# A change to a kernel

A Trainium2 kernel in raw Bass. Each change is traced through the code before it is run; then its result is given, and at the end why.

## The inputs

From the reference program:

~~~python
D_MODEL = 1024
BATCH = 1
SEQ = 512
DEPTH = 1
N_GROUPS = 4
GROUP_WIDTH = D_MODEL // N_GROUPS
HEAD_DIM = 64
GROUP_HEADS = GROUP_WIDTH // HEAD_DIM
CONV_CH = GROUP_WIDTH
CONV_WIDTH = 3
NSA_HEADS = GROUP_HEADS
CMP_LEN = 32
CMP_STRIDE = 16
SLC_LEN = 64
N_SLC = 16
WINDOW = 512
CMP_HIDDEN = GROUP_WIDTH
MLA_HEADS = GROUP_HEADS
Q_LORA = 3 * GROUP_WIDTH // 4
KV_LORA = GROUP_WIDTH // 2
NOPE_DIM = HEAD_DIM
ROPE_DIM = HEAD_DIM // 2
V_DIM = HEAD_DIM
ROPE_THETA = 10000.0
SB_HEADS = GROUP_HEADS
N_BUCKETS = 32
MAX_DISTANCE = 128
D_FF = 4 * D_MODEL
Q_BLOCK = 128
EPS = 1e-6
A_SIZES = [CONV_CH] * 3
NSA_SIZES = [NSA_HEADS * HEAD_DIM] + [HEAD_DIM] * 6 + [3 * NSA_HEADS]
MLA_SIZES = [Q_LORA, KV_LORA, ROPE_DIM]
SB_SIZES = [SB_HEADS * HEAD_DIM] * 3
IN_SIZES = A_SIZES + NSA_SIZES + MLA_SIZES + SB_SIZES
IN_COLS = sum(IN_SIZES)
f32 = jnp.float32
MEM_LEN = 256
HG_HEADS = 4
HG_KEY_DIM = 128
HG_VAL_DIM = 128
HG_KW = HG_HEADS * HG_KEY_DIM
HG_CHUNK = 64
def setup_inputs(seed=0):
    out = dict(first_inputs(seed))
    for name, value in second_inputs(seed + 1).items():
        if name != "x":
            out[name + "_2"] = value
    return out
def setup_inputs(seed=0):
    import zlib
    import numpy as np
    out = dict(_drawn_inputs(seed))
    spreads = {}
    factors = {'conv_b': 6.658,
     'nsa_q_norm': 8.0,
     'nsa_k_norm': 8.0,
     'mla_q_a_norm': 7.111,
     'mla_kv_norm': 5.164,
     'mla_q_norm': 7.855,
     'mla_k_norm': 7.165,
     'out_norm_w': 3.592,
     'norm2_w': 3.543,
     'norm_mix_2': 8.0,
     'lower_bounds_2': 8.0,
     'hg_norm_2': 8.0,
     'attn_sink_2': 8.0,
     'norm_mem_2': 8.0,
     'norm_mem_kv_2': 8.0,
     'norm_ffn_2': 20.468,
     'conv_b_2': 56.433,
     'final_norm_2': 8.039}
    for name, (base, spread) in spreads.items():
        noise = np.random.default_rng([zlib.crc32(name.encode()), seed]).standard_normal(out[name].shape)
        drawn = base * np.exp(spread * noise) if base else spread * noise
        out[name] = __import__('jax').numpy.asarray(drawn.astype(out[name].dtype))
    for name, factor in factors.items():
        out[name] = (out[name] * factor).astype(out[name].dtype)
    return out
~~~

## The kernel

This version passes the check below. Parts that the changes do not touch are left out, as marked.

~~~python
import math
from contextlib import ExitStack
import numpy as np
import concourse.bass as bass
from concourse import mybir
ALU = mybir.AluOpType
ACT = mybir.ActivationFunctionType
AX_X = mybir.AxisListType.X
F32 = mybir.dt.float32
F32R = mybir.dt.float32r
I32 = mybir.dt.int32
U32 = mybir.dt.uint32
P = 128
S = 512
D = 1024
TT = S // P
KT = D // P
EPS = 1e-6
MASKED = -1e30
NO_KEY = 1e28
SLOTS = 3
SLOT = 2048
PAIRS = 2
PART = 1024
# ... lines 25 to 32 left out
def make_consts():
    parts = {}
# ... lines 35 to 38 left out
    row, col = np.arange(P)[:, None], np.arange(P)[None, :]
# ... lines 40 to 74 left out
    at, where = 0, {}
# ... lines 76 to 92 left out
def two_blocks(nc, A, out):
    consts, where, _ = make_consts()
    ctx = ExitStack()
    with ctx:
        def sb(name, cols, dt=F32):
            return ctx.enter_context(nc.sbuf_tensor(name, [P, cols], dt))
        def sem(name):
            return ctx.enter_context(nc.semaphore(name))
        SHARED = where["suffix"][0]
# ... lines 102 to 107 left out
        for names in (b1_names, b2_names):
            at = SHARED
# ... lines 110 to 119 left out
        col_at, at = {}, 0
# ... lines 121 to 123 left out
        def col(name, i=0, rows=slice(0, P)):
            return col_sb[rows, col_at[name] + i:col_at[name] + i + 1]
        ring = sb("ring", SLOTS * SLOT)
        res = sb("res", KT * S)
        w_high = sb("w_high", PAIRS * PART, F32R)
        w_low = sb("w_low", PAIRS * PART, F32R)
        with nc.sbuf_tensor("mem_high", [P, KT * S], F32) as mem_high, \
                nc.sbuf_tensor("mem_low", [P, KT * S], F32) as mem_low:
            pass
        act_high = sb("act_high", KT * S, F32R)
        act_low = sb("act_low", KT * S, F32R)
        with nc.sbuf_tensor("below_rel", [P, 22 * S], F32), nc.sbuf_tensor("rel_parts", [P, 2 * S], F32R) as rel_parts, \
# ... lines 136 to 141 stand in the diff
        rb = sb("rb", 2 * S)
        with nc.sbuf_tensor("last_high", [P, PART], F32R) as last_high, \
                nc.sbuf_tensor("last_low", [P, PART], F32R) as last_low:
            pass
        in_rb = sb("in_rb", S)
        prob = sb("prob", 2 * S)
        prob_t = sb("prob_t", 2 * S)
        small = sb("small", 64)
        level_keys = sb("level_keys", S)
        def tile(buf, i, w=S):
            return buf[:, i * w:(i + 1) * w]
        def xt(k):
            return tile(res, k)
        def nt(k):
            return tile(act_high, k), tile(act_low, k)
        def ar(i, n=1):
            return arena[:, i * S:(i + n) * S]
        bank = [ctx.enter_context(nc.psum_tensor(f"bank{i}", [P, S], F32)) for i in range(8)]
# ... lines 160 to 176 left out
        hidden_used = sem("hidden_used")
        part_high = sem("part_high")
        part_out = sem("part_out")
        w_rounded = sem("w_rounded")
        w_split = sem("w_split")
# ... lines 182 to 187 left out
        taken_dve = sem("taken_dve")
# ... lines 189 to 191 left out
        big_rb = sem("big_rb")
# ... lines 193 to 232 left out
        sb_c = sem("sb_c")
        sb_l = sem("sb_l")
        sb_t = sem("sb_t")
# ... lines 236 to 241 stand in the diff
            ins.then_inc(own[who][1], 1)
            eng.wait_ge(own[who][1], own[who][0])
        def cut(w, r0, rows, c0, cols):
# ... lines 245 to 247 left out
        loads, load_at = [], {}
# ... lines 249 to 302 left out
        def slot(name):
            s = load_at[name] % SLOTS
            return ring[:, s * SLOT:(s + 1) * SLOT]
# ... lines 306 to 311 left out
        def part_list(i):
# ... lines 313 to 317 left out
            for cols, c0, src, *base in loads[i]:
                k, c = src.shape[1], src.shape[2]
                at = base[0] if base else 0
                found.append((dst[:, at:at + k * cols].rearrange("p (k c) -> p k c", c=cols)[:, :, c0:c0 + c], src))
            return found
        parts_of = [3 if x[0][0] == "wq" else len(x) for x in loads]
# ... lines 324 to 329 stand in the diff
        def use_banks(*banks):
            turn_of["banks"], turn_of["next"] = banks, 0
        def plan(name, who, load_name=None, ends=False, in_bank=None):
            if in_bank is None:
                in_bank = turn_of["banks"][turn_of["next"] % len(turn_of["banks"])]
                turn_of["next"] += 1
            bank_at[name] = in_bank
            tile_before[name] = tile_in.get(in_bank)
            tile_in[in_bank] = name
            tile_at[name] = len(tiles)
            tiles.append((name, who))
            if ends:
# ... lines 342 to 351 stand in the diff
            for i in range(2):
                plan(f"{kind}{h}{i}", "dve")
        plan("cq0", "dve", in_bank=4)
# ... lines 355 to 465 left out
            plan(f"mx{m}", "dve")
        for m in range(8):
# ... lines 468 to 478 stand in the diff
        split("ka", "p12", 0)
        split("va", "p12", P)
        for n, first in (("qr", 0), ("z", 2), ("v", 6), ("g", 8)):
            for h in range(8 if n == "z" else 4):
                split(f"{n}{h}", f"p{first + h // 2}", (h % 2) * P)
        for m in range(8):
            for n in ("ga", "gr"):
                split(f"{n}{m}", f"{n}{m // 2}", (m % 2) * P)
# ... lines 487 to 496 stand in the diff
        def taken(eng, name):
            n = tile_at[name]
            who = tiles[n][1]
            eng.wait_ge(taken_act if who == "act" else taken_dve, count(who, n + 1))
# ... lines 501 to 504 left out
        def filled(eng, name):
            eng.wait_ge(tile_filled, tile_at[name] + 1)
            return bank[bank_at[name]]
# ... lines 508 to 535 stand in the diff
                    else:
                        filled(eng, last)
                nc.scalar.activation(part(w_high, name), raw_part(name), ACT.Copy).then_inc(w_rounded, 1)
                next_part["act"] += 1
        PHASE_ENDS = ("s_v1", "wd31", "gr7", "we21")
        def ahead(eng, name):
            i = min(w_part_at[name] + PAIRS, *(w_part_at[e] for e in PHASE_ENDS if w_part_at[e] >= w_part_at[name]))\
                if name not in PHASE_ENDS else w_part_at[name]
            round_weights(eng, part_names[i])
        def low_ahead(eng, name):
            i = w_part_at[name]
            split_on_dve(eng, min(i + PAIRS, *(w_part_at[e] for e in PHASE_ENDS if w_part_at[e] >= i), len(w_parts) - 1))
        def split_on_dve(eng, upto):
# ... lines 549 to 554 stand in the diff
                nc.vector.tensor_tensor(part(w_low, name), raw_part(name), part(w_high, name).bitcast(F32),
                                        ALU.subtract).then_inc(w_split, 1)
                next_part["dve"] += 1
        def split_weights(eng, upto):
            while next_part["pool"] <= w_part_at[upto]:
                i = next_part["pool"]
                name = part_names[i]
                eng.wait_ge(w_rounded, i + 1)
                nc.gpsimd.tensor_tensor(part(w_low, name), raw_part(name), part(w_high, name).bitcast(F32),
                                        ALU.subtract).then_inc(w_split, 1)
                next_part["pool"] += 1
        AB, AV, AQ, KCVC, KSKW, KS2, KW2 = 0, 2, 4, 6, 7, 8, 9
        SZ = 10
# ... lines 568 to 636 left out
        def norm_sums(eng, name):
# ... lines 638 to 642 left out
            for i, a in enumerate(src):
                r0 = a.shape[0]
                at = (2 * (u % 2) + i) * S
# ... lines 646 to 668 left out
        bigs, big_at, split_big_at = [], {}, {}
# ... lines 670 to 694 left out
        def fin_sums(eng, src, first=False, last=False):
            if first:
                taken(eng, "d2n0")
            for t in range(TT):
                ins = nc.tensor.matmul(bank[bank_at["d2n0"]][:, t:t + 1], src[:, t * P:(t + 1) * P], ones[:, 0:1],
# ... lines 700 to 702 left out
        def fin_turn(eng, half, t, ks):
# ... lines 704 to 708 left out
            for k in ks:
                eng.wait_ge(fin_gained, 4 * half + k + 1)
                ins = nc.tensor.transpose(b[:, k * P:(k + 1) * P], ar(8 + 4 * half + k)[:, t * P:(t + 1) * P], ident)
            if KT // 2 - 1 in ks:
                ins.then_inc(fin_mm, 1)
        def fin_factor(eng):
            eng.wait_ge(fin_ss, 1)
            link(eng, "act", nc.scalar.activation(token_rb, bank[bank_at["d2n0"]][:, 0:TT], ACT.Ln, bias=eps_col,
                                                  scale=1.0 / D))
            nc.scalar.activation(token_rb, token_rb, ACT.Exp, scale=-0.5).then_inc(fin_rb, 1)
        acc = ctx.enter_context(nc.sbuf_tensor("acc", [P, S], F32))
# ... lines 720 to 737 left out
        def big_sum(eng, name):
            b = big_at[name]
            w = bigs[b][3]
            for k in range(8):
# ... lines 742 to 744 left out
                if k == 0:
                    if b > 1:
                        eng.wait_ge(big_ss, b - 1)
                    nc.gpsimd.tensor_copy(acc[:, 0:w], s_k).then_inc(big_add, 1)
                else:
                    eng.wait_ge(big_add, n)
                    nc.gpsimd.tensor_tensor(acc[:, 0:w], acc[:, 0:w], s_k, ALU.add).then_inc(big_add, 1)
        def big_total(eng, name):
            b = big_at[name]
            w = bigs[b][3]
            eng.wait_ge(big_add, 8 * b + 8)
            nc.tensor.matmul(bank[BIG_BANK][:, 0:w], ones, acc[:, 0:w], start=True, stop=True).then_inc(big_ss, 1)
        def big_factor(eng, name):
# ... lines 758 to 760 left out
            link(eng, "act", nc.scalar.activation(rb[:, 0:w], bank[BIG_BANK][:, 0:w], ACT.Ln, bias=eps_col,
                                                  scale=1.0 / D))
            nc.scalar.activation(rb[:, 0:w], rb[:, 0:w], ACT.Exp, scale=-0.5).then_inc(big_rb, 1)
        def big_apply(eng, name):
            b = big_at[name]
            src, dst, gain, w = bigs[b]
            eng.wait_ge(big_rb, b + 1)
# ... lines 768 to 773 left out
        def mix_high_again(eng, k):
            eng.wait_ge(mix_tmp, k + 1)
            nt_free(eng, "va", k)
            nc.scalar.activation(nt(k)[0], ar(12 + k), ACT.Copy).then_inc(mix_high, 1)
        def mix_low_again(eng, k):
            high, low = nt(k)
            eng.wait_ge(mix_high, k + 1)
            nc.vector.tensor_tensor(low, ar(12 + k), high.bitcast(F32), ALU.subtract).then_inc(mix_low, 1)
        def gained_high(eng, name, k, last_tile=None):
            src, _, gain, _ = bigs[big_at[name]]
            if last_tile:
                nt_free(eng, last_tile, k)
            nc.scalar.activation(nt(k)[0], src(k), ACT.Copy, scale=col(gain, k)).then_inc(big_high, 1)
        def gained_low(eng, name, k):
            src, _, gain, _ = bigs[big_at[name]]
            high, low = nt(k)
# ... lines 790 to 796 stand in the diff
            else:
                eng.wait_ge(nt_read, 7 * LAST_TILES.index(name) + k + 1)
        def big_ready(eng, name, k):
            eng.wait_ge(big_out, 8 * big_at[name] + k + 1)
# ... lines 801 to 817 left out
        def part_round(eng, name):
            src, (high, _) = splits[split_src_at[name]]
            nc.scalar.activation(high, src, ACT.Copy).then_inc(part_high, 1)
        def part_rest(eng, name):
            src, (high, low) = splits[split_src_at[name]]
            eng.wait_ge(part_high, split_src_at[name] + 1)
            nc.vector.tensor_tensor(low, src, high.bitcast(F32), ALU.subtract).then_inc(part_out, 1)
        def in_parts(eng, name):
            eng.wait_ge(part_out, split_src_at[name] + 1)
        def round_hidden(eng, name, parts, n, before, up, ready=None, then=None):
            for k in range(n):
                if k >= 8:
                    eng.wait_ge(hidden_used, before + k - 7)
                else:
                    nt_free(eng, f"{up}{n - 1}", k)
                if ready:
                    eng.wait_ge(ready, k + 1)
                else:
                    taken(eng, f"{up}{k}")
                part_round(eng, f"{name}{k}")
                if k == 3 and then:
                    then()
# ... lines 840 to 845 stand in the diff
                for qt in range(TT):
                    for kind in ("cmp", "slc", "win"):
                        units.append((kind, h, qt))
# ... lines 849 to 923 left out
        SCALE = {"cmp": 64 ** -0.5, "slc": 64 ** -0.5, "win": 64 ** -0.5, "mla": 96 ** -0.5, "gqa": 64 ** -0.5,
# ... lines 925 to 929 left out
        def shift(eng, u):
            kind, h, qt = units[u]
            scale, w = SCALE[kind], width(u)
# ... lines 933 to 941 left out
            if kind in ("slc", "win"):
                add = strips[:, h * S + (TT - 1 - qt) * P:(h + 1) * S]
# ... lines 944 to 1042 left out
        def attend_pe(eng, u0, u1, ahead_by=3, between=None):
# ... lines 1044 to 1054 left out
        def attend_act(eng, u0, u1, pair_end, between=None):
# ... lines 1056 to 1068 left out
        def attend_dve_early(eng, u0, u1, between=None):
# ... lines 1070 to 1081 left out
        def attend_dve(eng, u0, u1, between=None):
# ... lines 1083 to 1099 left out
        ST_AT = [0, 512, 896, 1152]
# ... lines 1101 to 1166 left out
        QH, FG, VR, GR, QA = 0, 4, 12, 16, 20
# ... lines 1168 to 1176 left out
        low, one_low, low_e = cols2[:, 0:8], cols2[:, 8:16], cols2[:, 16:32]
# ... lines 1178 to 1180 left out
        padded = [ar(22, 3)[:, 520 * i:520 * i + S + 2] for i in range(2)]
        conv_c, conv_e = (ar(25), ar(26)), (ar(27), ar(28))
# ... lines 1183 to 1220 left out
        conv2_out = sem("conv2_out")
        conv2_silu = sem("conv2_silu")
# ... lines 1223 to 1501 left out
        by_tile("nffn", A["norm_ffn_2"][0])
        for j in range(3):
            rows_of("cw2", A["conv_w_2"][0, j].rearrange("(k p) -> k p", p=P), 22 * j)
        by_tile("cb2", A["conv_b_2"][0])
        by_tile("fin", A["final_norm_2"])
        gain_load = column_loads.pop(0)
        cw2 = cw2_sb[:, :].rearrange("p (a c) -> p a c", c=64)
# ... lines 1509 to 1540 left out
        def _(eng):
# ... lines 1542 to 1571 left out
            for k in range(8):
                eng.wait_ge(mem_sq, k // 2 + 1)
                a = acc[:, 0:256]
                ins = nc.gpsimd.tensor_tensor(a, a, mem_square(k), ALU.add) if k else \
# ... lines 1576 to 1578 left out
            ins.then_inc(mem_sum, 1)
# ... lines 1580 to 1591 left out
            eng.dma_start(pos_i.bitcast(I32), A["positions_2"].to_broadcast([P, S])).then_inc(pos_in, 16)
# ... lines 1593 to 1602 left out
            eng.dma_start(rb[:, :], A["consts"][:, c0:c0 + 2 * S]).then_inc(carry_in, 16)
# ... lines 1604 to 1612 left out
            eng.wait_ge(mem_k_stored, 16)
            eng.wait_ge(mem_v_stored, 64)
            eng.dma_start(ar(16, 4), mem_k_dram).then_inc(mem_back, 16)
# ... lines 1616 to 1621 stand in the diff
            def turn_input(k):
                eng.wait_ge(x_in[k // 4], 16)
                b = open_tile(eng, f"x{k}")
# ... lines 1625 to 1630 left out
            nc.tensor.transpose(bank[7][0:P, 0:KT], row_stage[0:KT, 0, :], ident[0:KT, 0:KT]).then_inc(cols_turned, 1)
            square_sum(eng, 0)
            square_sum(eng, 1)
# ... lines 1634 to 1640 stand in the diff
                    if big:
                        big_ready(eng, big, k)
                    if parts:
                        in_parts(eng, f"{parts}{k}")
                    if name == "qr0":
                        eng.wait_ge(mix_low, k + 1)
                    a_high, a_low = nt(k)
                    passes = ((high, a_high), (high, a_low), (low, a_high))
                    for n, (w, a) in enumerate(passes):
                        last = nc.tensor.matmul(b[0:rows, :], w[:, k, 0:rows], a, start=k == 0 and n == 0,
                                                stop=k == KT - 1 and n == 2)
                    if name in LAST_TILES and k < KT - 1:
                        last.then_inc(nt_read, 1)
                if KT - 1 in ks:
                    last.then_inc(tile_filled, 1)
# ... lines 1656 to 1671 left out
            def down(name, hidden_name, parts, n, between=None):
                banks = [open_tile(eng, f"{name}{m}") if m < 4 else bank[m] for m in range(KT)]
                def step(k, m):
                    (a_high, a_low), w = nt(k % 8), [part(x, f"{parts}{k}")[:, m, :] for x in (w_high, w_low)]
                    for p, (w_, a) in enumerate(((w[0], a_high), (w[0], a_low), (w[1], a_high))):
                        ins = nc.tensor.matmul(banks[m][:, :], w_, a, start=k == 0 and p == 0,
                                               stop=k == n - 1 and p == 2)
# ... lines 1679 to 1687 stand in the diff
                    step(n - 2, m)
                    step(n - 1, m).then_inc(tile_filled, 1)
                    if between:
# ... lines 1691 to 1958 left out
            def att_branch(m, k):
# ... lines 1960 to 1962 left out
                at = 256 * k + (m % 2) * P
                ins = nc.tensor.matmul(bank[bank_at[f"att{m}"]][:, :], slot(f"ba{m // 2}")[:, at:at + P], ar(QA + k),
# ... lines 1965 to 1982 left out
            def rec_branch(m, k):
# ... lines 1984 to 1987 left out
                at = 512 * k + (m % 4) * P
                ins = nc.tensor.matmul(bank[bank_at[f"rec{m}"]][:, :], slot(f"br{m // 4}")[:, at:at + P], ar(QH + k),
                                       start=k == 0, stop=k == 3)
                if k == 3:
                    ins.then_inc(tile_filled, 1)
# ... lines 1993 to 2004 left out
            for m in range(8):
                features(f"memq{m}", big="mem" if m == 0 else None)
                if m == 0:
                    big_total(eng, "mem")
            taken(eng, "memq7")
            eng.wait_ge(mem_back, 32)
            attend_pe(eng, N_GQA, N_ALL)
# ... lines 2012 to 2023 stand in the diff
                        fin_turn(eng, 0, t, range(4))
            down("d2n", "e", "we", 22, first_half)
            eng.wait_ge(fin_sq, 7)
            fin_sums(eng, tile(sq, 2), first=True)
# ... lines 2028 to 2037 left out
        def _(eng):
            nc.scalar.preload_act_table_set("natural_log_exp_and_others")
            def take(name, dst, rows=P, w=S, func=ACT.Copy, scale=1.0, bias=0.0):
                b = filled(eng, name)
                nc.scalar.activation(dst, b[0:rows, 0:w], func, scale=scale, bias=bias).then_inc(taken_act, 1)
# ... lines 2043 to 2335 left out
            def pair_end_mem(eng, u):
                _, h, qt = units[u]
                if qt == TT - 1:
                    take_heads(eng, u, [ar(2 * h), ar(2 * h + 1)])
                    eng.wait_ge(head_out, 12 + 2 * h)
                    for i in range(2):
                        part_round(eng, f"o{2 * h + i}")
            attend_act(eng, N_GQA, N_ALL, pair_end_mem)
# ... lines 2344 to 2363 stand in the diff
            eng.wait_ge(fin_rb, 1)
            for t in range(TT):
                eng.wait_ge(fin_mm, t + 1)
                nc.scalar.activation(ar(2 * t), bank[bank_at[FIN_BANK[0, t]]][:, :], ACT.Copy,
                                     scale=token_rb[:, t:t + 1]).then_inc(fin_act, 1)
        @block.vector
        def _(eng):
# ... lines 2371 to 2374 left out
            def take(name, dst, rows=P, w=S):
                b = filled(eng, name)
                nc.vector.tensor_copy(dst, b[0:rows, 0:w]).then_inc(taken_dve, 1)
# ... lines 2378 to 2380 left out
            nc.vector.tensor_copy(col_sb[:, 0:KT], bank[7][:, 0:KT]).then_inc(cols_out, 1)
# ... lines 2382 to 2393 left out
            for h in range(4):
                ins = nc.vector.tensor_scalar(rel_rep[0:32, h, :], ones[0:32], rel_sb[0:32, h:h + 1], 8.0,
# ... lines 2396 to 2399 left out
            nc.vector.tensor_tensor(rel_low, whole, rel_high.bitcast(F32), ALU.subtract).then_inc(bias_rep, 1)
            eng.wait_ge(big_rb, 1)
            def take_normed(name, dst, rows=P):
                b = filled(eng, name)
                nc.vector.tensor_tensor(dst, b[0:rows, :], in_rb[0:rows, :], ALU.mult).then_inc(taken_dve, 1)
# ... lines 2405 to 2419 left out
            def rope(r, src, dsts, rows):
                eng.wait_ge(turned, r + 1)
                t1, t2 = rope_scratch[rows, 0:S], rope_scratch[rows, S:2 * S]
# ... lines 2423 to 2775 left out
            for m in range(8):
                b = filled(eng, f"rec{m}")
                eng.wait_ge(gate_sig, 2 * m + 2)
                dve.tensor_tensor(gate_at(m), b[:, :], gate_at(m), ALU.mult).then_inc(taken_dve, 1)
                taken(eng, f"rec{m}")
                dve.tensor_tensor(merge_at(m), merge_at(m), gate_at(m), ALU.add).then_inc(merged, 1)
# ... lines 2782 to 2785 left out
            for m in range(8):
                b = filled(eng, f"memq{m}")
                eng.wait_ge(big_rb, big_at["mem"] + 1)
                dve.tensor_tensor(ar(MEMQ + m), b[:, :], rb[:, 0:S], ALU.mult).then_inc(taken_dve, 1)
# ... lines 2790 to 2803 left out
            def conv2(m):
                g, c = padded[m % 2], conv_c[m % 2]
                b = filled(eng, f"g2_{m}")
                eng.wait_ge(big_rb, big_at["ffn2"] + 1)
                if m >= 2:
                    eng.wait_ge(conv2_out, m - 1)
                dve.tensor_tensor(g[:, 1:S + 1], b[:, :], rb[:, 0:S], ALU.mult).then_inc(taken_dve, 1)
                taken(eng, f"g2_{m}")
                w = [col("cw2", 22 * j + m) for j in range(3)]
# ... lines 2813 to 2832 stand in the diff
            split_on_dve(eng, w_part_at["we21"])
            for k in range(8):
                add_to_residual(f"d2n{k}", k)
# ... lines 2836 to 2862 left out
~~~

## The check

Each version is built for the chip and then run in the instruction-level simulator with its race detector on. The run must end, and the outputs must be finite and agree with the reference within bounds. A version can fail by a data race, a semaphore race, a deadlock, NaN or inf, wrong values, a read of memory that it has not written, or a refusal by the build. The simulator fills memory that was never written with NaN and refuses most reads of bytes that still belong to an earlier tile. The race detector takes semaphore waits and drains, with what follows from them, as order. Queue order serves between TensorE's matmuls and transposes, except in the row-tile case below; on another engine it does not order a compute instruction's write after an earlier compute instruction's read, whatever the distance. It also counts as data races, when nothing orders them, two engines on one PSUM bank and 32-partition quadrant, reads included; two matmuls from different row tiles of one tiling mode into one bank and quadrant; and two Pool instructions in which different Q7 cores both read or both write the same 16 partitions, the cores being counted from each operand's start partition. A wait on an engine's compute instruction covers its earlier compute instructions. Most reads of SBUF or PSUM bytes last written under another tensor's name are refused, padding included.

## Change 1, to the kernel above

~~~diff
--- before.py
+++ after.py
@@ -136,6 +136,8 @@
                 nc.sbuf_tensor("below_hot", [P, 2 * S], F32), nc.sbuf_tensor("hot_r", [P, 4 * S], F32R) as hot_r:
             pass
         arena = sb("arena", 32 * S)
+        with nc.sbuf_tensor("blocks_r", [P, 12 * S], F32R) as blocks_r:
+            pass
         strips = sb("strips", 4 * S)
         cmp_bias = sb("cmp_bias", 4 * S)
         sq = sb("sq", 4 * S)
@@ -236,6 +238,20 @@
         sb_e = sem("sb_e")
         sb_a = sem("sb_a")
         sb_o = sem("sb_o")
+        gained = sem("gained")
+        tok_sum = sem("tok_sum")
+        blk_high = sem("blk_high")
+        blk_low = sem("blk_low")
+        row_sum = sem("row_sum")
+        pool_low = sem("pool_low")
+        prod_done = sem("prod_done")
+        pair_first = sem("pair_first")
+        pair_sum = sem("pair_sum")
+        pair_mid = sem("pair_mid")
+        pair_left = sem("pair_left")
+        pair_cross = sem("pair_cross")
+        conv_first = sem("conv_first")
+        pair_out = sem("pair_out")
         own = {"act": [0, act_own], "dve": [0, dve_own], "pool": [0, pool_own]}
         def link(eng, who, ins):
             own[who][0] += 1
@@ -324,6 +340,14 @@
         def slot_ready(eng, name):
             i = load_at[name]
             eng.wait_ge(slot_in[i % SLOTS], 16 * sum(parts_of[j] for j in range(i % SLOTS, i + 1, SLOTS)))
+        FAST = 19
+        S2_T2, A11_B11, S3_T3, S1_T1, A12_B21, A22_T4, S4_B22 = range(7)
+        fast_order = [(n, j) for n in range(FAST) for j in range(7)]
+        fast_at = {x: i for i, x in enumerate(fast_order)}
+        def fast_load(n):
+            return f"u2_{1 + n // 2}" if n % 2 == 0 else f"g2_{2 + n // 2}"
+        def product_done(eng, n, j):
+            eng.wait_ge(prod_done, fast_at[n, j] + 1)
         tiles, tile_at, bank_at = [], {}, {}
         tile_before, tile_in = {}, {}
         turn_of = {"banks": (0, 1, 2, 3), "next": 0}
@@ -342,10 +366,24 @@
                 released[load_at[load_name]] = ("tile", len(tiles))
         released = {}
         w_parts, w_part_at = [], {}
+        on_pool = set()
+        fast_part = {}
+        def lows_before(i):
+            return sum(j not in on_pool for j in range(i))
         def split(name, load_name, c0, cols=P, last=None):
             w_part_at[name] = len(w_parts)
             w_parts.append((load_name, c0, cols, last or name))
-            released[load_at[load_name]] = ("split", len(w_parts))
+            released[load_at[load_name]] = ("split", lows_before(len(w_parts)))
+        def split_fast(q):
+            n, j = fast_order[q]
+            name = f"fast{q}"
+            fast_part[name] = q
+            w_part_at[name] = len(w_parts)
+            if j in (A11_B11, A12_B21):
+                on_pool.add(len(w_parts))
+            w_parts.append((fast_load(n), 0, 64, name))
+            if j == S4_B22:
+                released[load_at[fast_load(n)]] = ("split", lows_before(len(w_parts)))
         for k in range(KT):
             plan(f"x{k}", "dve")
         def plan_bias(h, kind):
@@ -468,11 +506,9 @@
             plan(f"memq{m}", "dve", f"mem_q{m // 2}", m % 2 == 1)
         for m in range(8):
             plan(f"memo{m}", "dve")
-        for i in range(11):
-            plan(f"g2_{2 * i}", "dve")
-            plan(f"g2_{2 * i + 1}", "dve", f"g2_{i}", True)
-            plan(f"u2_{2 * i}", "dve")
-            plan(f"u2_{2 * i + 1}", "dve", f"u2_{i}", True)
+        for n, i in (("g2_", 0), ("u2_", 0), ("g2_", 1)):
+            plan(f"{n}{2 * i}", "dve")
+            plan(f"{n}{2 * i + 1}", "dve", f"{n}{i}", True)
         plan_down("d2n")
         for h in range(4):
             split(f"qa{h}", f"p{10 + h // 2}", (h % 2) * P)
@@ -487,10 +523,11 @@
         for n, load_name in (("mx", "mix"), ("memq", "mem_q"), ("memo", "mem_o")):
             for m in range(8):
                 split(f"{n}{m}", f"{load_name}{m // 2}", (m % 2) * P)
-        for i in range(11):
-            for n in ("g2_", "u2_"):
-                for j in range(2):
-                    split(f"{n}{2 * i + j}", f"{n}{i}", j * P)
+        for n, i in (("g2_", 0), ("u2_", 0), ("g2_", 1)):
+            for j in range(2):
+                split(f"{n}{2 * i + j}", f"{n}{i}", j * P)
+        for q in range(len(fast_order)):
+            split_fast(q)
         split_rows("we", "d2_", 22, "d2n")
         def count(who, n):
             return sum(w == who for _, w in tiles[:n])
@@ -508,28 +545,62 @@
         def wait_released(eng, i):
             kind, value = released[i]
             eng.wait_ge({"tile": tile_filled, "split": w_split, "cmp": cmp_read}[kind], value)
+        sum_tmp = ((tile(prob, 0), tile(prob, 1)), (tile(prob_t, 0), tile(prob_t, 1)))
+        def row_block(n, i, j):
+            return slot(fast_load(n)).rearrange("p (k c) -> p k c", c=256)[:, 4 * j:4 * j + 4, i * P:(i + 1) * P]
+        def packed(x, c=P):
+            return x.rearrange("p (k c) -> p k c", c=c)
+        def fast_raw(n, j):
+            return {S2_T2: packed(sum_tmp[1][n % 2]), A11_B11: row_block(n, 0, 0), S3_T3: row_block(n, 1, 0),
+                    S1_T1: packed(sum_tmp[0][n % 2]), A12_B21: row_block(n, 0, 1), A22_T4: row_block(n, 1, 1),
+                    S4_B22: packed(sum_tmp[1][n % 2])}[j]
         def raw_part(name):
+            if name in fast_part:
+                return fast_raw(*fast_order[fast_part[name]])
             load_name, c0, cols, _ = w_parts[w_part_at[name]]
             if cols == D:
                 return slot(load_name)[:, c0:c0 + D].rearrange("p (k c) -> p k c", c=P)
             return slot(load_name).rearrange("p (k c) -> p k c", c=256)[:, :, c0:c0 + cols]
         LAST_PARTS = ("wd31", "we21")
         part_names = list(w_part_at)
-        in_pairs = [name for name in part_names if name not in LAST_PARTS]
+        in_pairs = [name for name in part_names if name not in LAST_PARTS and name not in fast_part]
+        in_pairs.insert(in_pairs.index("we0"), "")
         pair_at = {name: i for i, name in enumerate(in_pairs)}
         def part(buf, name):
             cols = min(w_parts[w_part_at[name]][2], P)
+            if name in fast_part:
+                at = (2 * (pair_at["g2_2"] % PAIRS) + fast_part[name]) % 4 * S
+                return packed(buf[:, at:at + S])
             if name in LAST_PARTS:
                 return (last_high if buf is w_high else last_low)[:, :].rearrange("p (k c) -> p k c", c=cols)
             at = (pair_at[name] % PAIRS) * PART
             return buf[:, at:at + KT * cols].rearrange("p (k c) -> p k c", c=cols)
+        sum_order = [(0, S1_T1), (0, S2_T2), (0, S3_T3)]
+        for n in range(FAST):
+            if n + 1 < FAST:
+                sum_order += [(n + 1, S1_T1), (n + 1, S2_T2)]
+            sum_order.append((n, S4_B22))
+            if n + 1 < FAST:
+                sum_order.append((n + 1, S3_T3))
+        sum_at = {x: i for i, x in enumerate(sum_order)}
         next_part = {"act": 0, "pool": 1, "dve": 0}
         def round_weights(eng, upto):
             while next_part["act"] <= w_part_at[upto]:
                 i = next_part["act"]
                 name = part_names[i]
                 slot_ready(eng, w_parts[i][0])
-                if name not in LAST_PARTS and pair_at[name] >= PAIRS:
+                if name in fast_part:
+                    q = fast_part[name]
+                    n, j = fast_order[q]
+                    if (n, j) in sum_at:
+                        eng.wait_ge(row_sum, sum_at[n, j] + 1)
+                    if q >= 4:
+                        eng.wait_ge(prod_done, q - 3)
+                    else:
+                        filled(eng, f"g2_{2 + q // 2}")
+                elif name in ("we0", "we1"):
+                    eng.wait_ge(prod_done, len(fast_order) - 1 + int(name[2:]))
+                elif name not in LAST_PARTS and pair_at[name] >= PAIRS:
                     last = w_parts[w_part_at[in_pairs[pair_at[name] - PAIRS]]][3]
                     if isinstance(last, int):
                         eng.wait_ge(hidden_used, last)
@@ -549,6 +620,9 @@
             while next_part["dve"] <= upto:
                 i = next_part["dve"]
                 name = part_names[i]
+                if i in on_pool:
+                    next_part["dve"] += 1
+                    continue
                 eng.wait_ge(w_rounded, i + 1)
                 if name == "wo0":
                     eng.wait_ge(w_split, i)
@@ -790,7 +864,7 @@
             eng.wait_ge(big_high, 8 * split_big_at[name] + k + 1)
             nc.vector.scalar_tensor_tensor(low, src(k), col(gain, k), high.bitcast(F32), ALU.mult, ALU.subtract)\
                 .then_inc(big_out, 1)
-        LAST_TILES = ("wo7", "up31", "va", "mx7", "memo7", "u2_21")
+        LAST_TILES = ("wo7", "up31", "va", "mx7", "memo7", "g2_3")
         def nt_free(eng, name, k):
             if k == KT - 1:
                 filled(eng, name)
@@ -840,6 +914,72 @@
                 if k >= 3:
                     round_weights(eng, f"{parts}{k - 1}")
             round_weights(eng, f"{parts}{n - 1}")
+        TOK_RAW = (ar(16, 2), ar(18, 2), ar(20, 2), ar(29, 2))
+        def token_block(i, j):
+            return packed(ar(8 + 4 * i, 4), S)[:, :, 256 * j:256 * (j + 1)]
+        def tok_raw(j):
+            if j in (A11_B11, A12_B21, S4_B22):
+                return token_block(*{A11_B11: (0, 0), A12_B21: (1, 0), S4_B22: (1, 1)}[j])
+            return packed(TOK_RAW[{S1_T1: 0, S2_T2: 1, S3_T3: 2, A22_T4: 3}[j]], 256)
+        BLOCK_ORDER = (A11_B11, S2_T2, S3_T3, S1_T1, A12_B21, A22_T4, S4_B22)
+        FRESH = (A11_B11, S2_T2, S3_T3)
+        RENEWED = (S1_T1, A12_B21, A22_T4, S4_B22)
+        def tok_part(j):
+            if j in FRESH:
+                at = 4 * S * FRESH.index(j)
+                return packed(blocks_r[:, at:at + 2 * S], 256), packed(blocks_r[:, at + 2 * S:at + 4 * S], 256)
+            at = 2 * S * RENEWED.index(j)
+            return packed(act_high[:, at:at + 2 * S], 256), packed(act_low[:, at:at + 2 * S], 256)
+        def block_high(eng, j):
+            if j in (A11_B11, A12_B21, S4_B22):
+                eng.wait_ge(gained, 4 if j == A11_B11 else KT)
+            else:
+                eng.wait_ge(tok_sum, {S1_T1: 0, S2_T2: 1, S3_T3: 2, A22_T4: 3}[j] + 1)
+            if j in RENEWED:
+                nt_free(eng, "g2_3", 2 * RENEWED.index(j) + 1)
+            nc.scalar.activation(tok_part(j)[0], tok_raw(j), ACT.Copy).then_inc(blk_high, 1)
+        def block_low(eng, j):
+            high, low = tok_part(j)
+            eng.wait_ge(blk_high, BLOCK_ORDER.index(j) + 1)
+            nc.vector.tensor_tensor(low, tok_raw(j), high.bitcast(F32), ALU.subtract).then_inc(blk_low, 1)
+        def fast_bank(n, j):
+            return bank[4 * ((n + 1) % 2) + {S2_T2: 0, A11_B11: 0, S3_T3: 1, S1_T1: 1, A12_B21: 2, A22_T4: 3, S4_B22: 3}[j]]
+        def pair_kept(n):
+            return in_rb[:, 256 * (n % 2):256 * (n % 2) + 256]
+        def pair_total(n):
+            return acc[:, 256 * (n % 2):256 * (n % 2) + 256]
+        def pair_totals(n):
+            return (ar(31), level_keys[:, :])[n % 2]
+        def fast_dst(n):
+            if n % 2:
+                two = ar(22, 3)[:, 257:257 + 528].rearrange("p (a c) -> p a c", c=264)[:, :, 0:256]
+                return padded[0][:, 1:257], two, padded[1][:, 257:513]
+            m = 2 + n
+            both = ar(m, 2)
+            return both[:, 0:256], packed(both[:, 256:768], 256), both[:, 768:1024]
+        def keep_first(eng, n):
+            product_done(eng, n, A11_B11)
+            if n >= 2:
+                eng.wait_ge(pair_left, n - 1)
+            nc.scalar.activation(pair_kept(n), fast_bank(n, A11_B11)[:, 0:256], ACT.Copy).then_inc(pair_first, 1)
+        def add_first(eng, n):
+            eng.wait_ge(pair_first, n + 1)
+            nc.vector.tensor_tensor(pair_total(n), fast_bank(n, S2_T2)[:, 256:512], pair_kept(n), ALU.add)                .then_inc(pair_sum, 1)
+        def right_corner(eng, n):
+            product_done(eng, n, S1_T1)
+            b = fast_bank(n, S1_T1)
+            eng.wait_ge(pair_sum, n + 1)
+            total = pair_total(n).unsqueeze(1).to_broadcast([P, 2, 256])
+            link(eng, "dve", nc.vector.tensor_tensor(packed(pair_totals(n), 256), packed(b[:, :], 256), total, ALU.add))
+            nc.vector.tensor_tensor(fast_dst(n)[2], b[:, 0:256], pair_totals(n)[:, 256:512], ALU.add).then_inc(pair_mid, 1)
+        def left_corner(eng, n):
+            product_done(eng, n, A12_B21)
+            nc.vector.tensor_tensor(fast_dst(n)[0], fast_bank(n, A12_B21)[:, 0:256], pair_kept(n), ALU.add)                .then_inc(pair_left, 1)
+        def cross_corners(eng, n):
+            product_done(eng, n, S4_B22)
+            eng.wait_ge(pair_mid, n + 1)
+            b = packed(fast_bank(n, S4_B22)[:, :], 256)
+            nc.vector.tensor_tensor(fast_dst(n)[1], b, packed(pair_totals(n), 256), ALU.add).then_inc(pair_cross, 1)
         units = []
         for hp in range(2):
             for h in (2 * hp, 2 * hp + 1):
@@ -1616,6 +1756,48 @@
             eng.dma_start(ar(20, 4), mem_v_dram).then_inc(mem_back, 16)
             big_sum(eng, "mem")
             big_sum(eng, "ffn2")
+            def row_sums(n, first):
+                pool = nc.gpsimd
+                one, two = packed(sum_tmp[0][n % 2]), packed(sum_tmp[1][n % 2])
+                if first:
+                    slot_ready(eng, fast_load(n))
+                    if n >= 2:
+                        eng.wait_ge(w_split, lows_before(w_part_at[f"fast{fast_at[n - 2, S4_B22]}"] + 1))
+                    pool.tensor_tensor(one, row_block(n, 1, 0), row_block(n, 1, 1), ALU.add).then_inc(row_sum, 1)
+                    eng.wait_ge(row_sum, sum_at[n, S1_T1] + 1)
+                    pool.tensor_tensor(two, one, row_block(n, 0, 0), ALU.subtract).then_inc(row_sum, 1)
+                else:
+                    pool.tensor_tensor(row_block(n, 1, 0), row_block(n, 0, 0), row_block(n, 1, 0), ALU.subtract)\
+                        .then_inc(row_sum, 1)
+            def last_row_sum(n):
+                two = packed(sum_tmp[1][n % 2])
+                eng.wait_ge(w_split, lows_before(w_part_at[f"fast{fast_at[n, S2_T2]}"] + 1))
+                nc.gpsimd.tensor_tensor(two, row_block(n, 0, 1), two, ALU.subtract).then_inc(row_sum, 1)
+            def row_low(n, j):
+                name = f"fast{fast_at[n, j]}"
+                eng.wait_ge(w_rounded, w_part_at[name] + 1)
+                nc.gpsimd.tensor_tensor(part(w_low, name), raw_part(name), part(w_high, name).bitcast(F32),
+                                        ALU.subtract).then_inc(pool_low, 1)
+            row_sums(0, True)
+            t1, t2, t3, t4 = (packed(x, 256) for x in TOK_RAW)
+            eng.wait_ge(gained, 4)
+            nc.gpsimd.tensor_tensor(t1, token_block(0, 1), token_block(0, 0), ALU.subtract).then_inc(tok_sum, 1)
+            eng.wait_ge(gained, KT)
+            eng.wait_ge(tok_sum, 1)
+            nc.gpsimd.tensor_tensor(t2, token_block(1, 1), t1, ALU.subtract).then_inc(tok_sum, 1)
+            nc.gpsimd.tensor_tensor(t3, token_block(1, 1), token_block(0, 1), ALU.subtract).then_inc(tok_sum, 1)
+            eng.wait_ge(tok_sum, 2)
+            nc.gpsimd.tensor_tensor(t4, token_block(1, 0), t2, ALU.subtract).then_inc(tok_sum, 1)
+            row_sums(0, False)
+            row_low(0, A11_B11)
+            for n in range(FAST):
+                if n + 1 < FAST:
+                    row_sums(n + 1, True)
+                row_low(n, A12_B21)
+                last_row_sum(n)
+                if n + 1 < FAST:
+                    row_low(n + 1, A11_B11)
+                    row_sums(n + 1, False)
         @block.tensor
         def _(eng):
             eng.wait_ge(const_in, 16)
@@ -1634,7 +1816,7 @@
             def features(name, rows=P, big=None, parts=None, ks=range(KT)):
                 if 0 in ks:
                     open_tile(eng, name)
-                    eng.wait_ge(w_split, w_part_at[name] + 1)
+                    eng.wait_ge(w_split, lows_before(w_part_at[name] + 1))
                 b = bank[bank_at[name]]
                 high, low = part(w_high, name), part(w_low, name)
                 for k in ks:
@@ -1679,9 +1861,12 @@
                     return ins
                 for k in range(n):
                     in_parts(eng, f"{hidden_name}{k}")
-                    eng.wait_ge(w_split, w_part_at[f"{parts}{k}"] + 1)
+                    eng.wait_ge(w_split, lows_before(w_part_at[f"{parts}{k}"] + 1))
                     if k < n - 2:
                         for m in range(KT):
+                            if name == "d2n" and k == 0 and m in (0, 4):
+                                eng.wait_ge(pair_left, FAST - (m == 0))
+                                eng.wait_ge(pair_cross, FAST - (m == 0))
                             last = step(k, m)
                         last.then_inc(hidden_used, 1)
                 for m in range(KT):
@@ -2012,12 +2197,42 @@
             eng.wait_ge(head_out, 18)
             for m in range(8):
                 features(f"memo{m}", parts="o" if m == 0 else None)
-            for i in range(11):
-                for n in ("g2_", "u2_"):
-                    for j in range(2):
-                        features(f"{n}{2 * i + j}", big="ffn2" if (i, n, j) == (0, "g2_", 0) else None)
-                        if (i, n, j) == (0, "g2_", 0):
-                            big_total(eng, "ffn2")
+            for n, i in (("g2_", 0), ("u2_", 0), ("g2_", 1)):
+                for j in range(2):
+                    features(f"{n}{2 * i + j}", big="ffn2" if (i, n, j) == (0, "g2_", 0) else None)
+                    if (i, n, j) == (0, "g2_", 0):
+                        big_total(eng, "ffn2")
+            def fast_product(q):
+                n, j = fast_order[q]
+                name = f"fast{q}"
+                i = w_part_at[name]
+                if i in on_pool:
+                    eng.wait_ge(pool_low, 2 * n + (1 if j == A11_B11 else 2))
+                else:
+                    eng.wait_ge(w_split, lows_before(i + 1))
+                eng.wait_ge(blk_low, BLOCK_ORDER.index(j) + 1)
+                if j == S2_T2 and n == 1:
+                    taken(eng, "g2_3")
+                if n >= 2:
+                    if j == S2_T2:
+                        eng.wait_ge(pair_sum, n - 1)
+                    if j == S3_T3:
+                        eng.wait_ge(pair_mid, n - 1)
+                    if j == A12_B21:
+                        eng.wait_ge(pair_left, n - 1)
+                    if j == A22_T4:
+                        eng.wait_ge(pair_cross, n - 1)
+                b = fast_bank(n, j)
+                at = 256 if j in (S2_T2, S3_T3, A22_T4) else 0
+                high, low = part(w_high, name), part(w_low, name)
+                b_high, b_low = tok_part(j)
+                for k in range(4):
+                    for p, (w, a) in enumerate(((high, b_high), (high, b_low), (low, b_high))):
+                        last = nc.tensor.matmul(b[:, at:at + 256], w[:, k, :], a[:, k, :],
+                                                start=k == 0 and p == 0, stop=k == 3 and p == 2)
+                last.then_inc(prod_done, 1)
+            for q in range(len(fast_order)):
+                fast_product(q)
             def first_half(m):
                 if m == 6:
                     for t in range(TT):
@@ -2344,20 +2559,75 @@
             big_norm_behind("ffn2", "memo", "g2_0")
             nc.scalar.preload_act_table_set("silu_and_others")
             eng.wait_ge(pads, 1)
-            for m in range(22):
+            def round_fast(q):
+                if q < len(fast_order):
+                    round_weights(eng, f"fast{q}")
+            def silu(m):
+                eng.wait_ge(conv2_out, m + 1)
+                if 2 <= m < 4:
+                    taken(eng, f"u2_{m - 2}")
+                elif m >= 4:
+                    eng.wait_ge(pair_out, m // 2 - 1)
+                nc.scalar.activation(conv_e[m % 2], conv_c[m % 2], ACT.Silu).then_inc(conv2_silu, 1)
+            def conv_start(m):
+                if m % 2 == 0:
+                    eng.wait_ge(pair_left, m - 2)
+                    eng.wait_ge(pair_cross, m - 2)
+                eng.wait_ge(conv2_silu, m - 1)
+                nc.scalar.activation(conv_c[m % 2], padded[m % 2][:, 0:S], ACT.Identity, scale=col("cw2", m),
+                                     bias=col("cb2", m)).then_inc(conv_first, 1)
+            for m in range(2):
                 filled(eng, f"g2_{m}")
                 ahead(eng, f"g2_{m}")
-                if m % 2:
-                    for i in (m - 1, m):
-                        eng.wait_ge(conv2_out, i + 1)
-                        if i >= 2:
-                            taken(eng, f"u2_{i - 2}")
-                        nc.scalar.activation(conv_e[i % 2], conv_c[i % 2], ACT.Silu).then_inc(conv2_silu, 1)
-                    for i in (m - 1, m):
-                        if i < 21:
-                            ahead(eng, f"u2_{i}")
+            for m in range(2):
+                silu(m)
+            ahead(eng, "u2_0")
+            block_high(eng, A11_B11)
+            round_weights(eng, "g2_3")
+            block_high(eng, S2_T2)
+            round_fast(0)
+            round_fast(1)
+            block_high(eng, S3_T3)
+            block_high(eng, S1_T1)
+            silu(2)
+            block_high(eng, A12_B21)
+            round_fast(2)
+            block_high(eng, A22_T4)
+            block_high(eng, S4_B22)
+            for n in range(FAST):
+                s0 = 7 * n
+                round_fast(s0 + 3)
+                if n % 2 == 0 and n:
+                    conv_start(n + 2)
+                    conv_start(n + 3)
+                if n % 2:
+                    silu(n + 2)
+                round_fast(s0 + 4)
+                keep_first(eng, n)
+                round_fast(s0 + 5)
+                round_fast(s0 + 6)
+                if n % 2 == 0 and n:
+                    silu(n + 2)
+                round_fast(s0 + 7)
+                round_fast(s0 + 8)
+                round_fast(s0 + 9)
+            silu(21)
             nc.scalar.preload_act_table_set("natural_log_exp_and_others")
-            round_hidden(eng, "e", "we", 22, 30, "u2_", None, lambda: ahead(eng, "u2_21"))
+            def hidden_free(k):
+                if k >= KT:
+                    eng.wait_ge(hidden_used, 30 + k - 7)
+                else:
+                    product_done(eng, FAST - 1, RENEWED[k // 2])
+            for k in range(22):
+                hidden_free(k)
+                if k < 2:
+                    taken(eng, f"u2_{k}")
+                else:
+                    eng.wait_ge(pair_out, k // 2)
+                part_round(eng, f"e{k}")
+                if k >= 3:
+                    round_weights(eng, f"we{k - 1}")
+            round_weights(eng, "we21")
             for k in range(KT):
                 fin_square(eng, k)
             fin_factor(eng)
@@ -2813,20 +3083,80 @@
                 link(eng, "dve", dve.tensor_scalar(c, g[:, 0:S], w[0], col("cb2", m), ALU.mult, ALU.add))
                 link(eng, "dve", dve.scalar_tensor_tensor(c, g[:, 1:S + 1], w[1], c, ALU.mult, ALU.add))
                 dve.scalar_tensor_tensor(c, g[:, 2:S + 2], w[2], c, ALU.mult, ALU.add).then_inc(conv2_out, 1)
-            for i in range(11):
-                for m in (2 * i, 2 * i + 1):
-                    conv2(m)
-                    low_ahead(eng, f"g2_{m}")
-                for m in (2 * i, 2 * i + 1):
-                    x = conv_e[m % 2]
-                    eng.wait_ge(conv2_silu, m + 1)
-                    link(eng, "dve", dve.tensor_tensor(x, x, rb[:, 0:S], ALU.mult))
-                    if m == 21:
-                        for k in range(4):
-                            part_rest(eng, f"e{k}")
-                    b = filled(eng, f"u2_{m}")
-                    dve.tensor_tensor(ar(m), x, b[:, :], ALU.mult).then_inc(taken_dve, 1)
-                    low_ahead(eng, f"u2_{m}")
+            def normed_block(k):
+                eng.wait_ge(big_rb, big_at["ffn2"] + 1)
+                dve.scalar_tensor_tensor(ar(8 + k), xt(k), col("nffn", k), rb[:, 0:S], ALU.mult, ALU.mult)\
+                    .then_inc(gained, 1)
+            def times_gate(m):
+                x = conv_e[m % 2]
+                eng.wait_ge(conv2_silu, m + 1)
+                link(eng, "dve", dve.tensor_tensor(x, x, rb[:, 0:S], ALU.mult))
+                b = filled(eng, f"u2_{m}")
+                dve.tensor_tensor(ar(m), x, b[:, :], ALU.mult).then_inc(taken_dve, 1)
+            def low_fast(q):
+                if q < len(fast_order):
+                    split_on_dve(eng, w_part_at[f"fast{q}"])
+            def conv_tap(m, j):
+                g, c = padded[m % 2], conv_c[m % 2]
+                if j == 1:
+                    eng.wait_ge(conv_first, m - 3)
+                ins = dve.scalar_tensor_tensor(c, g[:, j:S + j], col("cw2", 22 * j + m), c, ALU.mult, ALU.add)
+                if j == 1:
+                    link(eng, "dve", ins)
+                else:
+                    ins.then_inc(conv2_out, 1)
+            def gate_pair(n):
+                eng.wait_ge(conv2_silu, n + 4)
+                eng.wait_ge(pair_left, n + 1)
+                eng.wait_ge(pair_cross, n + 1)
+                dve.tensor_tensor(ar(2 + n, 2), ar(2 + n, 2), ar(27, 2), ALU.mult).then_inc(pair_out, 1)
+            for m in range(2):
+                conv2(m)
+                low_ahead(eng, f"g2_{m}")
+                for k in range(4 * m, 4 * m + 4):
+                    normed_block(k)
+            times_gate(0)
+            low_ahead(eng, "u2_0")
+            block_low(eng, A11_B11)
+            times_gate(1)
+            split_on_dve(eng, w_part_at["g2_3"])
+            conv2(2)
+            block_low(eng, S2_T2)
+            low_fast(1)
+            block_low(eng, S3_T3)
+            block_low(eng, S1_T1)
+            low_fast(2)
+            block_low(eng, A12_B21)
+            block_low(eng, A22_T4)
+            block_low(eng, S4_B22)
+            for n in range(FAST):
+                s0 = 7 * n
+                low_fast(s0 + 3)
+                if n:
+                    cross_corners(eng, n - 1)
+                if n % 2:
+                    gate_pair(n - 1)
+                low_fast(s0 + 5)
+                if n == 0:
+                    conv2(3)
+                add_first(eng, n)
+                if n % 2 == 0 and n:
+                    conv_tap(n + 2, 1)
+                low_fast(s0 + 6)
+                if n % 2 == 0 and n:
+                    conv_tap(n + 2, 2)
+                right_corner(eng, n)
+                low_fast(s0 + 7)
+                if n % 2 == 0 and n:
+                    conv_tap(n + 3, 1)
+                left_corner(eng, n)
+                low_fast(s0 + 9)
+                if n % 2 == 0 and n:
+                    conv_tap(n + 3, 2)
+            for k in range(4):
+                part_rest(eng, f"e{k}")
+            cross_corners(eng, FAST - 1)
+            gate_pair(FAST - 1)
             for k in range(4, 22):
                 split_on_dve(eng, w_part_at[f"we{k - 2}"])
                 part_rest(eng, f"e{k}")
~~~

### Trace

1. The diff, hunk by hunk.
- `blocks_r`, 12*S F32R, opened and closed after `arena`.
- Fourteen semaphores.
- `FAST = 19`, seven products per pair of feature tiles.
- `lows_before`, `on_pool`, `split_fast`: `w_split` counts DVE lows only.
- Tiles cut to g2_0..3 and u2_0..1; splits likewise, then 133 `fast` parts.
- `raw_part`, `part`, `in_pairs`, `sum_order`, `round_weights`: slots of `w_high`/`w_low` and their waits.
- DVE skips `on_pool`; `LAST_TILES` ends in g2_3.
- Token blocks, banks and corner sums.
- Pool: row sums, token sums, lows.
- PE: `fast_product`, changed `w_split` waits, new waits in `down`.
- ACT and DVE: the new loops.

2. Algebra. The rows give S1=A21+A22, S2=S1-A11, S3=A11-A21, S4=A12-S2. The tokens give T1=B12-B11, T2=B22-T1, T3=B22-B12, T4=B21-T2. `add_first` forms U=A11B11+S2T2. `right_corner` adds U to `[S1T1 | S3T3]` and then S1T1 to the second half, which is C22. `cross_corners` gives S4B22+U+S1T1=C12 and A22T4+U+S3T3=C21, the sign being right because T4 is negated. `left_corner` gives C11. The destination `both` holds C11, C12, C21, C22 in that order. For odd n, offset 257 with step 264 gives `padded[0]` columns 257..512 and, from 521, `padded[1]` columns 1..256. The edge columns 0 and 513 stay untouched.

3. Scaling. `normed_block` multiplies by gain and `rb`, so fast results need no `rb`; `gate_pair` applies none. Tiles 0 and 1 still use it in `times_gate`, and `conv2` applies it for g2_2 and g2_3. The scaling is consistent.

4. Does `blocks_r` damage a live tensor? Its 12*S lies exactly where `strips`, `cmp_bias`, `sq` (4*S each) follow. S3_T3 covers `sq`. The Pool reads of `sq` for ffn2 precede the total matmul, `big_rb` and `gained`, hence any block write. The final squares rewrite `sq` under its own name after `down` has filled their tiles, hence after all products. Other omitted late readers of `strips` cannot be seen.

5. Weight slots. Call the slot parity of g2_2 x. Then q=0,1 use region x and q=2,3 the other. For q<4 the wait is `filled` of g2_2 or g2_3; for q>=4, `prod_done >= q-3` means product q-4 ended. At the end q=132 and q=129 are in region x, q=130 and 131 in the other. The inserted `""` puts we0 in the other region: its wait is 132, so products up to 131 have ended. we1 is in region x and waits 133. Both match.

6. `w_split` counts. Pool lows raise `pool_low`, two per n, in order A11(0), A12(0), A11(1), A12(1); PE waits 2n+1 and 2n+2. `features`, `down` and `released` use `lows_before`. The body of `split_rows` is left out.

7. In-place row sums. `row_block(n,1,0)` is overwritten by S3 after S1 has read it; Pool has waited on `row_sum` for S1. `two` is rewritten as S4 after `w_split` covers S2's low, itself behind `w_rounded`. At n+2, the wait on S4's low of n covers every reader of `sum_tmp`. A slot reload waits for S4's low; ACT's S4 rounding waited `row_sum`, so both Pool lows, issued earlier, are covered. The `sum_order` list agrees with Pool: S1,S2,S3 of 0, then S1,S2 of n+1, S4 of n, S3 of n+1.

8. Banks. n=0 uses 4..7, n=1 uses 0..3 after `taken(eng, "g2_3")`. Could an ordinary tile still occupy 4..7 at n=0? `down` opens only m<4 as tiles and uses `bank[m]` bare above, which points to turns in 0..3. For n>=2, `pair_sum`, `pair_mid`, `pair_left`, `pair_cross` at n-1 free banks 0,1,2,3 of the group. ACT's read in `keep_first` precedes DVE's through `pair_first`. Two starts share a bank, but the first group has finished and only bits are cleared. `down` waits 18 for m=0 (banks 0..3, n=17) and 19 for m=4 (n=18).

9. Same-engine reuse on DVE. `right_corner(n)` rewrites `pair_totals(n)` read by `cross_corners(n-2)`. PE's S1 product has no wait on `pair_cross`, so is it open? `eng.wait_ge(pair_sum, n + 1)` waits on `add_first(n)`, issued after cross(n-1), so it is ordered. The same wait covers `conv_tap(5,2)` before n=3 rewrites `padded[1]`. `pair_total` reuse at n+2 is covered by the `link` in `right_corner`. In `keep_first`, `pair_left >= n-1` covers both readers of `in_rb`. ACT's `padded` read is seen through `conv_first`.

10. Arena. ar(8..15) hold tokens; n=6 first writes ar(8). PE needed all seven `blk_low` values in n=0, and the T sums came before those. n=14..18 write ar(16..21), whose raw sums are equally consumed. `gate_pair` waits left and cross. `conv_e` reuse: silu(4) waits `pair_out` 1, gate_pair(0) at n=1; silu(21) waits 9, gate_pair(16) at n=17. `conv_start(m)` waits silu m-2 before rewriting `conv_c`.

11. Deadlock, first trip. ACT runs silu(0),(1), A11 high, g2_3 rounding, S2 high, q=0,1, S3, S1, silu(2), A12, q=2, A22, S4. DVE runs conv2(2) after g2_3's low and needs nothing later of ACT. Its `low_fast(2)` waits for q=2, which needs no later DVE work. conv2(3) comes after q=5, whose rounding needs product 1 only.

12. Middle trip n=2, s0=14. ACT rounds q=17, `conv_start(4)` needs `pair_cross` 2, which DVE issues after low 17. Rounding 18 needs product 14, then `keep_first`, 19, 20. silu(4) needs `conv_tap(4,2)`, placed after low 20 and before `right_corner`. Rounding 20 needs Pool's S4, behind `row_low` of 18, already rounded. Rounding 23 needs product 19, whose low DVE has issued. At n=3, gate_pair(2) needs silu(5), ahead of q=25 on ACT. No cycle appears.

13. Last trip. q=132 is the last; higher calls are skipped. Rounding e0..e3 comes before we0, and DVE does cross(18) and gate_pair(18) before the we lows. we2 waits for hidden step 0, which those lows permit. `pair_out` reaches 10 for e20 and e21. `hidden_free` waits on the product that read each half of `act_high`.

14. Legality. Each DVE sum has one PSUM input, Pool none; outputs at PSUM come from PE in fp32. Reused `acc`, `in_rb`, `level_keys` keep their names and are written before being read.

15. No fault follows from the printed lines. The riskiest access is `right_corner` over `pair_totals`, closed by the `pair_sum` wait. Residual risk lies in omitted users of `strips` or ar(31), and in rounding through the extra sums. The forecast is a pass.

Verdict before the run: it passes the check (chance of passing: 82 in 100).

### Result

The version passed the check. It also gave the right result on a Trainium2 chip.

## Why change 1 passed

A near version failed with a data race:

~~~text
RaceCondition: Single-core race (core 0)
READ(arena) without proper synchronization with prior op WRITE(arena) which is Activation instruction #992, but this READ is only synchronized with Activation instructions through #991.
Prior Instruction I-12523 : ACT Activation wait:S[taken_dve]>=167 out=[dt.float32@arena_set+14336:[[16384, 128], [1, 512]]] in=[dt.float32@arena_set+13312:[[16384, 128], [1, 512]], 0, 1, 0] func=ActivationFunctionType.Silu  update:S[conv2_silu]++1
[cut]
~~~

From that version to this one:

~~~diff
--- before.py
+++ after.py
@@ -2607,6 +2607,6 @@
                 round_fast(s0 + 5)
                 round_fast(s0 + 6)
-                if n % 2 == 0:
-                    silu(n + 2 if n else 3)
+                if n % 2 == 0 and n:
+                    silu(n + 2)
                 round_fast(s0 + 7)
                 round_fast(s0 + 8)
~~~

The easiest place to break it is the count of gate activations. `gate_pair(n)` reads `ar(27, 2)` and is held by `eng.wait_ge(conv2_silu, n + 4)`, which is right only if each `silu(m)` runs once. Here silu(0), (1), (2) come before the loop. `silu(n + 2)` for n=1 to 18 then gives 3 to 20, and `silu(21)` ends it: 22 in all. The condition `n % 2 == 0 and n` keeps n=0 out.

The near version had `silu(n + 2 if n else 3)`, so silu(3) ran at n=0 and again at n=1 through the unchanged `if n % 2: silu(n + 2)`. The first run brought `conv2_silu` to 4, so `gate_pair(0)`'s wait for 4 no longer covered the second.

The message fits. Its Silu I-12523 writes offset 14336 = 28*512, ar(28), from 13312 = 26*512, ar(26). Its wait on `taken_dve` belongs to m=2 or 3, and odd m leaves 3. The reader is cut off; likely it is `gate_pair(0)`. Activation #991 is then likely the rounding of q=10, whose low DVE waits for just before.

The rule is in the check and message: a wait covers only increments its count requires, here one run too few.

The trace in hindsight. The forecast was right. Two details are wrong, and neither bears on the verdict. Step 1 says `w_split` counts DVE lows only, but the printed `split_weights` raises it from Pool too; what `lows_before` leaves out is only the fast lows in `on_pool`. Step 13 speaks of each half of `act_high`, but `RENEWED` has four parts of 2*S in its 8*S, so `hidden_free` waits per quarter. Step 12 places silu(4) and silu(5), and step 10 the reuse of `conv_e`, but no step counts `conv2_silu` against `gate_pair`'s n + 4, the count the near version broke. Recounted, it holds: pair n needs silu(n+2) and silu(n+3), the increments n+3 and n+4. Steps 5, 8 and 9, on weight regions, banks and the corner sums, did most of the deciding. Step 4 rested on unseen readers of `strips`, step 6 on the unprinted `split_rows`, and step 8 inferred the tile banks. The pass and the chip's right result settle those doubts for this version, including ar(31) and the rounding through the extra sums.

To carry over. When a change moves or special-cases calls in a hand-written pipeline, list each call that increments a counted semaphore over the first trips and check that each index runs once. A repeated call lets a fixed-count wait pass before the last write.
